# A change to a kernel

A Trainium2 kernel in Tile. Each change is traced through the code before it is run; then its result is given, and at the end why.

## The inputs

From the reference program:

~~~python
D_MODEL = 2048
BATCH = 1
SEQ = 256
DEPTH = 1
D_MIX = D_MODEL
RET_HEADS = 4
RET_DK = 256
RET_DV = 256
RET_CHUNK = 128
ROPE_BASE = 10000.0
NSA_HEADS = 8
NSA_KV_GROUPS = 2
NSA_HPG = NSA_HEADS // NSA_KV_GROUPS
NSA_DH = 128
CMP_LEN = 32
CMP_STRIDE = 16
SEL_LEN = 64
SEL_TOPK = 16
SEL_Q_BLOCK = 64
WIN = 512
WIN_Q_BLOCK = 128
N_BRANCH = 3
REL_BUCKETS = 32
REL_MAX_DIST = 128
D_FF = 5632
EPS = 1e-6
NEG = -1e30
FORCE = 1e4
RET_W = RET_HEADS * RET_DV
NSA_W = NSA_HEADS * NSA_DH
KV_W = NSA_KV_GROUPS * NSA_DH
IN_SPLITS = [RET_HEADS * RET_DK, RET_HEADS * RET_DK, RET_W, RET_W, NSA_W,
             KV_W, KV_W, KV_W, KV_W, KV_W, KV_W, NSA_HEADS * N_BRANCH]
D_IN = sum(IN_SPLITS)
kernel_name = "hymba_retnet_nsa_macaron_block"
_drawn_inputs = setup_inputs
def setup_inputs(seed: int = 0) -> dict:
    key = jax.random.key(seed)
    ks = jax.random.split(key, 24)
    f32 = jnp.float32
    def nrm(k, shape, scale):
        return jax.random.normal(k, shape, f32) * scale
    def gain(k, shape):
        return 1.0 + 0.05 * jax.random.normal(k, shape, f32)
    L, dh = CMP_LEN, NSA_DH
    return {
        "x": nrm(ks[0], (BATCH, SEQ, D_MODEL), 1.0),
        "ffn1_norm": gain(ks[1], (DEPTH, D_MODEL)),
        "ffn1_w1": nrm(ks[2], (DEPTH, D_MODEL, D_FF), D_MODEL ** -0.5),
        "ffn1_w3": nrm(ks[3], (DEPTH, D_MODEL, D_FF), D_MODEL ** -0.5),
        "ffn1_w2": nrm(ks[4], (DEPTH, D_FF, D_MODEL), D_FF ** -0.5),
        "mix_norm": gain(ks[5], (DEPTH, D_MODEL)),
        "w_in": nrm(ks[6], (DEPTH, D_MODEL, D_IN), D_MODEL ** -0.5),
        "ret_gn_gain": gain(ks[7], (DEPTH, RET_W)),
        "cmp_pe_k": nrm(ks[8], (DEPTH, L, dh), 0.1),
        "cmp_w1_k": nrm(ks[9], (DEPTH, L, dh, dh), (L * dh) ** -0.5),
        "cmp_w2_k": nrm(ks[10], (DEPTH, dh, dh), dh ** -0.5),
        "cmp_pe_v": nrm(ks[11], (DEPTH, L, dh), 0.1),
        "cmp_w1_v": nrm(ks[12], (DEPTH, L, dh, dh), (L * dh) ** -0.5),
        "cmp_w2_v": nrm(ks[13], (DEPTH, dh, dh), dh ** -0.5),
        "w_out": nrm(ks[14], (DEPTH, D_MIX, D_MODEL), D_MIX ** -0.5),
        "ffn2_norm": gain(ks[15], (DEPTH, D_MODEL)),
        "ffn2_w1": nrm(ks[16], (DEPTH, D_MODEL, D_FF), D_MODEL ** -0.5),
        "ffn2_w3": nrm(ks[17], (DEPTH, D_MODEL, D_FF), D_MODEL ** -0.5),
        "ffn2_w2": nrm(ks[18], (DEPTH, D_FF, D_MODEL), D_FF ** -0.5),
        "rel_bias": nrm(ks[19], (NSA_HEADS, REL_BUCKETS), 0.5),
        "final_norm": gain(ks[20], (D_MODEL,)),
    }
def setup_inputs(seed=0):
    import zlib
    import numpy as np
    out = dict(_drawn_inputs(seed))
    spreads = {}
    factors = {'ret_gn_gain': 3.027, 'cmp_pe_k': 31.297, 'cmp_pe_v': 3.189, 'ffn2_norm': 3.023}
    for name, (base, spread) in spreads.items():
        noise = np.random.default_rng([zlib.crc32(name.encode()), seed]).standard_normal(out[name].shape)
        drawn = base * np.exp(spread * noise) if base else spread * noise
        out[name] = __import__('jax').numpy.asarray(drawn.astype(out[name].dtype))
    for name, factor in factors.items():
        out[name] = (out[name] * factor).astype(out[name].dtype)
    return out
~~~

## The kernel

This version passes the check below.

~~~python
import numpy as np
import concourse.bass as bass
import concourse.tile as tile
from concourse import mybir
from concourse.masks import make_identity
F32 = mybir.dt.float32
F32R = mybir.dt.float32r
BF16 = mybir.dt.bfloat16
AF = mybir.ActivationFunctionType
ALU = mybir.AluOpType
AX = mybir.AxisListType
P = 128
D = 2048
S = 256
FF = 5632
KT = D // P
FB = FF // P
CH = 4
RH = 4
G = 2
HPG = 4
NCMP = 15
EPS = 1e-6
NEG = -1e30
WMAX = 1120
SCALE = 128 ** -0.5
WARM = 8
def _blocks_a(w, cols):
    n = len(cols)
    out = np.empty((n, 4, P, 4, 256), np.float32)
    for i, c in enumerate(cols):
        out[i] = w[:, c:c + 256].reshape(4, 4, P, 256).transpose(0, 2, 1, 3)
    return out.reshape(n * 4, P, 1024)
def _blocks_b(w, c0, rows=None):
    k = w.shape[0]
    return w[:, c0:c0 + 512].reshape(k // 256, 2, P, 512).transpose(0, 2, 1, 3).reshape(k // 256, P, 1024)
def _chunks(w):
    return np.concatenate([_blocks_b(w, 512 * c) for c in range(CH)])
def _layout(i):
    a = {}
    x = i["x"][0]
    a["x"] = np.ascontiguousarray(x)
    a["xt"] = np.ascontiguousarray(x.T.reshape(KT, P, S).transpose(1, 0, 2))
    for f in ("ffn1", "ffn2"):
        both = np.stack([i[f"{f}_{n}"][0].reshape(KT, P, FB, P) for n in ("w1", "w3")])
        first = both[:, :, :, :2].reshape(2, 8, 2, P, 2, P).transpose(1, 3, 2, 4, 0, 5).reshape(8, P, 1024)
        rest = both[:, :, :, 2:].reshape(2, CH, 4, P, FB - 2, P).transpose(4, 1, 3, 2, 0, 5).reshape(-1, P, 1024)
        a[f"{f}_w13"] = np.concatenate([first, rest])
        a[f"{f}_w2"] = _chunks(i[f"{f}_w2"][0])
    a["gains"] = np.ascontiguousarray(
        np.stack([i[n][0].reshape(KT, P).T for n in ("ffn1_norm", "mix_norm", "ffn2_norm")], axis=1))
    w = i["w_in"][0]
    cols = [5120, 5376, 5632, 6144] + [4096 + 256 * j for j in range(4)]
    for h in range(RH):
        cols += [256 * h, 1024 + 256 * h]
    a["win_a"] = _blocks_a(w, cols)
    vg = np.concatenate([w[:, 5888:6144], w[:, 6656:6680]], axis=1)
    a["win_vg"] = np.ascontiguousarray(vg.reshape(4, 4, P, 280).transpose(0, 2, 1, 3).reshape(4, P, 1120))
    a["win_vw"] = _blocks_a(w, [6400])
    a["win_b"] = np.concatenate([_blocks_b(w, c) for c in (2048, 2560, 3072, 3584)])
    wo = i["w_out"][0]
    a["wout"] = _chunks(np.concatenate([wo[1024:], wo[:1024]]))
    for n in "kv":
        a[f"cw1{n}"] = np.ascontiguousarray(
            i[f"cmp_w1_{n}"][0].reshape(2, 4, 4, P, P).transpose(1, 3, 2, 0, 4).reshape(4, P, 1024))
        a[f"cw2{n}"] = np.ascontiguousarray(i[f"cmp_w2_{n}"][0])
    a["pe"] = np.ascontiguousarray(np.stack([i["cmp_pe_k"][0].T, i["cmp_pe_v"][0].T], axis=1))
    a["gn"] = np.ascontiguousarray(i["ret_gn_gain"][0].reshape(8, P).T)
    a["fin"] = np.ascontiguousarray(i["final_norm"])
    a["relb"] = np.ascontiguousarray(np.tile(i["rel_bias"].T, (3, 1)))
    return a
def _bucket(n):
    n = np.maximum(n, 0)
    nf = np.maximum(n, 1).astype(np.float32)
    large = 16 + (np.log(nf / np.float32(16)) / np.float32(np.log(8.0)) * np.float32(16)).astype(np.int32)
    return np.where(n < 16, n, np.minimum(large, 31))
def _constants():
    import ml_dtypes
    c = {}
    half = 128
    inv = np.float32(10000.0) ** (-np.arange(half, dtype=np.float32) / np.float32(half))
    ang = np.arange(S, dtype=np.float32)[None, :] * inv[:, None].astype(np.float32)
    c["cs"] = np.stack([np.cos(ang), np.sin(ang)], axis=1).astype(np.float32)
    lg = np.log(1.0 - 2.0 ** (-5.0 - np.arange(RH)))
    d = np.arange(S)[None, :] - np.arange(P)[:, None]
    dec = np.where(d >= 0, np.exp(np.maximum(d, 0)[None] * lg[:, None, None]), 0.0) / 16.0
    c["dec"] = np.ascontiguousarray(dec.transpose(1, 0, 2)).astype(np.float32)
    r = np.arange(512) - 256
    oh = np.zeros((97, 512), np.float32)
    for part in range(3):
        oh[32 * part + _bucket(r), np.arange(512)] = (r >= 0)
    oh[96] = np.where(r < 0, NEG, 0.0)
    c["oh"] = np.stack([oh, oh[:, ::-1]], axis=1).astype(ml_dtypes.bfloat16)
    q = np.arange(P)[:, None]
    c["cmask"] = (q >= 16 * np.arange(16)[None, :] + 31).astype(np.float32)
    return c
class Weights:
    LOADS, SPLITS = 4, 2
    def __init__(self, nc, pool, specs):
        self.nc, self.pool, self.specs = nc, pool, specs
        self.raw, self.parts = {}, {}
        self.at = self.loaded = self.split = 0
        self.side = {}
    def pieces(self, j, n, parts):
        m = parts[j] if j < len(parts) else 1
        return [slice(n // m * i, n // m * (i + 1)) for i in range(m)]
    def load(self):
        ap, n = self.specs[self.loaded]
        t = self.pool.tile([P, WMAX], F32, tag="raw", bufs=self.LOADS, name="raw")
        for s in self.pieces(self.loaded, n, (2,)):
            self.nc.sync.dma_start(t[:, s], ap[:, s])
        self.raw[self.loaded] = t
        self.loaded += 1
    def divide(self, after=None):
        j = self.split
        while self.loaded <= j:
            self.load()
        _, n = self.specs[j]
        raw = self.raw.pop(j)
        hi = self.pool.tile([P, WMAX], F32R, tag="hi", bufs=3, name="hi")
        lo = self.pool.tile([P, WMAX], F32R, tag="lo", bufs=3, name="lo")
        for i, s in enumerate(self.pieces(j, n, (4, 4))):
            self.nc.scalar.copy(hi[:, s], raw[:, s])
            self.nc.vector.tensor_tensor(lo[:, s], raw[:, s], hi[:, s].bitcast(F32), op=ALU.subtract)
            if after:
                after(i)
        self.parts[j] = (hi, lo)
        self.split += 1
    def later(self, n, fn):
        self.side.setdefault(self.at + n, []).append(fn)
    def next(self):
        n = len(self.specs)
        while self.split < min(n, self.at + 1 + self.SPLITS):
            self.divide()
        while self.loaded < min(n, self.at + self.LOADS):
            self.load()
        for fn in self.side.pop(self.at, []):
            fn()
        got = self.parts.pop(self.at)
        self.at += 1
        return got
def program(tc, I, out):
    nc = tc.nc
    with (
        tc.tile_pool(name="keep", bufs=1) as keep,
        tc.tile_pool(name="wp", bufs=1) as wp,
        tc.tile_pool(name="st", bufs=2) as st,
        tc.tile_pool(name="ps", bufs=4, space=bass.MemoryType.PSUM) as pp,
        tc.tile_pool(name="dr", bufs=1, space=bass.MemoryType.DRAM) as dr,
    ):
        body(tc, nc, I, out, keep, wp, st, pp, dr)
def body(tc, nc, I, out, keep, wp, st, pp, dr):
    def ps(name):
        return pp.tile([P, 512], F32, tag="ps", name=name)
    def pm(name):
        return pp.tile([P, 512], F32, tag="pm", name=name)
    def tt(o, a, b, op):
        return nc.vector.tensor_tensor(o, a, b, op=op)
    specs = []
    def add(name, idx, n=1024):
        specs.append((I[name][idx], n))
    def add_pair(na, a, nb, b):
        for k in range(3):
            add(na, 4 * a + k)
        for k in range(3):
            add(nb, 4 * b + k)
        add(na, 4 * a + 3)
        add(nb, 4 * b + 3)
    def add_ffn(f):
        for t in range(FB * CH):
            add(f"{f}_w13", t)
        for t in range(CH * 22):
            add(f"{f}_w2", t)
    add_ffn("ffn1")
    add_pair("win_a", 0, "win_a", 1)
    for t in range(8, 16):
        add("win_a", t)
    for j, n in enumerate("kv"):
        for t in range(4):
            add("win_a", 16 + 4 * j + t)
            add(f"cw1{n}", t)
    for t in range(24, 32):
        add("win_a", t)
    for t in range(4):
        add("win_vg", t, 1120)
    for t in range(4):
        add("win_vw", t)
    for t in range(16):
        add("win_b", t)
    for h in range(RH):
        for t in range(8):
            add("win_a", 32 + 8 * h + t)
    for t in range(16, 32):
        add("win_b", t)
    for t in range(32):
        add("wout", t)
    add_ffn("ffn2")
    W = Weights(nc, wp, specs)
    xs = keep.tile([P, 2, D], F32, name="xs")
    ident = keep.tile([P, P], F32, name="ident")
    ones = keep.tile([P, P], F32, name="ones")
    gains = keep.tile([P, 3, KT], F32, name="gains")
    mhalf = keep.tile([P, 16], F32, name="mhalf")
    def xt_tile(x, c, name):
        x.append(keep.tile([P, 4, 2, S], F32R, tag=f"x{c}", name=f"{name}c{c}"))
    def split_x(xt, src, xg, gain, eng=nc.vector):
        eng.tensor_tensor(xg, src, gain[:, :, None].to_broadcast(list(xg.shape)), op=ALU.mult)
        nc.scalar.copy(xt[:, :, 0, :], xg)
        tt(xt[:, :, 1, :], xg, xt[:, :, 0, :].bitcast(F32), ALU.subtract)
    x1 = []
    for c in range(CH):
        xt_tile(x1, c, "x1")
    ss1 = st.tile([P, 2, CH], F32, name="ss1", bufs=1)
    def x1_pieces(j):
        return [slice(0, 1), slice(1, 2)] if j == 0 else [slice(0, 2)]
    def x1_load(landed, j, eng=nc.sync):
        for k in x1_pieces(j):
            eng.dma_start(landed[:, j, k, :], I["xt"][:, 2 * j + k.start:2 * j + k.stop, :])
    def x1_split(landed, j, ks=range(2)):
        for k in ks:
            c, kc = divmod(2 * j + k, 4)
            raw, gain = landed[:, j, k, :], gains[:, 0, 2 * j + k:2 * j + k + 1]
            hi, lo = x1[c][:, kc, 0, :], x1[c][:, kc, 1, :]
            nc.scalar.activation(hi, raw, AF.Copy, scale=gain)
            nc.vector.scalar_tensor_tensor(lo, raw, gain, hi.bitcast(F32), op0=ALU.mult, op1=ALU.subtract)
    nc.vector.memset(ones, 1.0)
    nc.vector.memset(mhalf, -0.5)
    warm = pm("warm")
    for k in range(WARM):
        nc.tensor.matmul(warm[:, :P], ones, ones, start=True, stop=True)
    def first_loads(fp):
        landed = fp.tile([P, KT, S], F32, tag="late", name="landed").rearrange("p (j k) s -> p j k s", k=2)
        nc.scalar.dma_start(gains, I["gains"])
        x1_load(landed, 0, nc.scalar)
        W.load()
        W.load()
        x1_load(landed, 1)
        W.load()
        x1_load(landed, 2)
        W.load()
        for j in range(3, 8):
            x1_load(landed, j)
        x1_split(landed, 0, [0])
        W.divide(lambda i: x1_split(landed, 0, [1]) if i == 1 else None)
        x1_split(landed, 1)
        W.divide()
        for j in range(2, 8):
            W.later(j - 2, lambda j=j: x1_split(landed, j))
        for k in range(2 * CH):
            c, t = divmod(k, 2)
            W.later(1 + k // 2, lambda c=c, t=t: nc.sync.dma_start(
                xs[:, t, 512 * c:512 * c + 512], I["x"][t * P:(t + 1) * P, 512 * c:512 * c + 512]))
            W.later(7 + k // 2, lambda c=c, t=t: sumsq(ss1, t, c))
    make_identity(nc, ident)
    def sumsq(ss, t, c):
        junk = st.tile([P, 512], F32, tag="junk", name="junk", bufs=1)
        nc.scalar.activation(junk, xs[:, t, 512 * c:512 * c + 512], AF.Square, accum_out=ss[:, t, c:c + 1])
    def rsqrt(o, v, n, mul, eng=nc.gpsimd):
        eng.tensor_scalar(o, v, mul, EPS, op0=ALU.mult, op1=ALU.add)
        nc.gpsimd.tensor_tensor(o, o, mhalf[:, :n], op=ALU.pow)
    def norm_start(ss, name):
        tot = st.tile([P, 2], F32, tag="tot", name=name + "t")
        nc.vector.tensor_reduce(tot, ss, axis=AX.X, op=ALU.add)
        rs = st.tile([P, 2], F32, tag="rs", name=name + "s")
        rsqrt(rs, tot, 2, 1.0 / D)
        dg = st.tile([P, 2, P], F32, tag="xg", name=name + "d", bufs=3)
        for t in range(2):
            nc.vector.tensor_scalar(dg[:, t, :], ident, rs[:, t:t + 1], None, op0=ALU.mult)
        return rs, dg
    def norm_row(dg, name):
        pr = ps(name + "p")
        nc.tensor.matmul(pr[:, :S], ones, dg.rearrange("p t s -> p (t s)"), start=True, stop=True)
        R = st.tile([P, S], F32, tag="R", name=name + "R", bufs=1)
        nc.vector.tensor_copy(R, pr[:, :S])
        return R
    def transpose_chunk(norm, x, c, t):
        pt = ps("pt")
        pt3 = pt.rearrange("p (j k) -> p j k", j=4)
        for j in range(4):
            nc.tensor.transpose(pt3[:, j, :], xs[:, t, 512 * c + P * j:512 * c + P * j + P], ident)
        xg = st.tile([P, 4, P], F32, tag="xg", name="xg", bufs=3)
        split_x(x[c][:, :, :, t * P:(t + 1) * P], pt3, xg, gains[:, norm, 4 * c:4 * c + 4])
    def tile_a(x, accs, c):
        hi, lo = (w[:, :1024].rearrange("p (k n) -> p k n", k=4) for w in W.next())
        for k in range(4):
            xk = x[c][:, k]
            for f, acc in enumerate(accs):
                cs = slice(f * P, (f + 1) * P)
                nc.tensor.matmul(acc, hi[:, k, cs], xk.rearrange("p j s -> p (j s)"), start=(c == 0 and k == 0),
                                 stop=False, skip_group_check=True)
                nc.tensor.matmul(acc[:, :S], lo[:, k, cs], xk[:, 0, :], start=False, stop=(c == 3 and k == 3),
                                 skip_group_check=True)
    def close_a(accs, dst):
        for f, acc in enumerate(accs):
            nc.scalar.copy(dst[:, f, :], acc[:, S:])
            tt(dst[:, f, :], acc[:, :S], dst[:, f, :], ALU.add)
    def block_a(x, dst, after=None):
        accs = pm("pa"), pm("pa")
        for c in range(CH):
            tile_a(x, accs, c)
            if after:
                after()
        close_a(accs, dst)
    def pair_a(x, da, db):
        aa, ab = [(pm("pa"), pm("pa")) for _ in range(2)]
        for accs, c in [(aa, 0), (aa, 1), (aa, 2), (ab, 0), (ab, 1), (ab, 2), (aa, 3), (ab, 3)]:
            tile_a(x, accs, c)
        close_a(aa, da)
        close_a(ab, db)
    def unit_b(lhs, ntiles, kper, width, last=None):
        acc = pm("p0"), pm("p1")
        held = 3 if last else 1
        def products(i, parts, t, cs=slice(0, width), o=None):
            hi, lo = (x[:, :kper * width].rearrange("p (k n) -> p k n", k=kper) for x in parts)
            for k in range(kper):
                a, b = lhs(i * kper + k, t)
                first = (i == 0 if o is None else i == ntiles - held) and k == 0
                end = i == ntiles - 1 and k == kper - 1
                to = acc[t][:, cs] if o is None else o
                check = dict(skip_group_check=bool(last))
                nc.tensor.matmul(to, a, hi[:, k, cs], start=first, stop=False, **check)
                nc.tensor.matmul(to, a, lo[:, k, cs], start=False, stop=False, **check)
                nc.tensor.matmul(to, b, hi[:, k, cs], start=False, stop=end, **check)
        for i in range(0, ntiles - held):
            parts = W.next()
            for t in range(2):
                products(i, parts, t)
        kept = []
        for j in range(held):
            kept.append(W.next())
            products(ntiles - held + j, kept[j], 0)
        if not last:
            products(ntiles - 1, kept[0], 1)
            return acc
        half = width // 2
        for j in range(held):
            products(ntiles - held + j, kept[j], 1, slice(0, half))
        last(acc)
        rest = pm("p2")[:, :half]
        for j in range(held):
            products(ntiles - held + j, kept[j], 1, slice(half, width), rest)
        return rest
    def lhs_x(x):
        def f(kt, t):
            c, k = divmod(kt, 4)
            return [x[c][:, k, j, t * P:(t + 1) * P] for j in range(2)]
        return f
    def up_tile(x, kt0, accs):
        nk = 8 // len(accs)
        hi, lo = (w[:, :1024].rearrange("p (k f n) -> p k f n", k=nk, n=P) for w in W.next())
        for k in range(nk):
            kt = kt0 + k
            xk = x[kt // 4][:, kt % 4]
            for f, acc in enumerate(accs):
                nc.tensor.matmul(acc, hi[:, k, f, :], xk.rearrange("p j s -> p (j s)"), start=(kt == 0), stop=False,
                                 skip_group_check=True)
                nc.tensor.matmul(acc[:, :S], lo[:, k, f, :], xk[:, 0, :], start=False, stop=(kt == KT - 1),
                                 skip_group_check=True)
    def ffn(x, get_row, row_at, finish, final=None, first=None):
        with tc.tile_pool(name="ff", bufs=1) as fp:
            hh = fp.tile([P, FB, S], F32R, name="hh")
            hl = [fp.tile([P, FB - KT, S], F32R, name="hl")]
            got = []
            if first:
                first(fp)
            def low(b):
                return hl[0][:, b, :] if b < FB - KT else hl[1][:, b - FB + KT, :]
            def gate(b, acc):
                r = fp.tile([P, 2, S], F32, tag="r", name="r", bufs=2)
                u = fp.tile([P, 2, S], F32, tag="u", name="u", bufs=2)
                for f in range(2):
                    nc.scalar.copy(r[:, f, :], acc[f][:, S:])
                    tt(u[:, f, :], acc[f][:, :S], r[:, f, :], ALU.add)
                def end():
                    tt(u, u, got[0][:, None, :].to_broadcast([P, 2, S]), ALU.mult)
                    nc.scalar.activation(r[:, 0, :], u[:, 0, :], AF.Silu)
                    tt(u[:, 1, :], u[:, 1, :], r[:, 0, :], ALU.mult)
                    nc.scalar.copy(hh[:, b, :], u[:, 1, :])
                    if b == FB - KT:
                        hl.append(fp.tile([P, KT, S], F32R, tag="late", name="hl1"))
                    tt(low(b), u[:, 1, :], hh[:, b, :].bitcast(F32), ALU.subtract)
                if got:
                    end()
                else:
                    W.later(row_at + b - 8, end)
            W.later(row_at, lambda: got.append(get_row()))
            accs = [pm("up") for _ in range(4)]
            for i in range(8):
                up_tile(x, 2 * i, accs)
            gate(0, accs[:2])
            gate(1, accs[2:])
            for b in range(2, FB):
                accs = pm("pu"), pm("pv")
                for c in range(CH):
                    up_tile(x, 4 * c, accs)
                gate(b, accs)
            def lhs_h(kt, t):
                return hh[:, kt, t * P:(t + 1) * P], low(kt)[:, t * P:(t + 1) * P]
            for c in range(CH):
                if final and c == CH - 1:
                    final(unit_b(lhs_h, 22, 2, 512, lambda p: finish(c, p)))
                else:
                    finish(c, unit_b(lhs_h, 22, 2, 512))
    rs = {}
    def first_row():
        rs[0] = norm_start(ss1, "n0")
        return norm_row(rs[0][1], "n0")
    def into(x, ss, norm, scale):
        def f(c, p):
            for t in range(2):
                xc = xs[:, t, 512 * c:512 * c + 512]
                if scale == 1.0:
                    tt(xc, xc, p[t], ALU.add)
                else:
                    nc.vector.scalar_tensor_tensor(xc, p[t], scale, xc, op0=ALU.mult, op1=ALU.add)
                sumsq(ss, t, c)
            if c == CH - 1:
                rs[norm] = norm_start(ss, f"n{norm}")
            for t in range(2):
                W.later(t + 1 + (c == CH - 1), lambda t=t: turn(c, t))
        def turn(c, t):
            if t == 0:
                xt_tile(x, c, f"x{norm + 1}")
            transpose_chunk(norm, x, c, t)
        return f
    oh = keep.tile([97, 2, 512], BF16, name="oh")
    relb = keep.tile([96, 8], F32, name="relb")
    rb = keep.tile([97, 8], BF16, name="rb")
    scr1 = dr.tile([8, 384], F32, name="scr1")
    scr = dr.tile([P, 8, 384], F32, name="scr")
    def bias_rows():
        part = [keep.tile([96, 8], BF16, name=f"part{j}") for j in range(3)]
        for j in range(3):
            nc.vector.tensor_copy(part[j], relb)
            nc.vector.tensor_copy(rb[32 * j:32 * j + 32, :], part[j][32 * j:32 * j + 32, :])
            if j < 2:
                tt(relb, relb, part[j], ALU.subtract)
        nc.vector.memset(rb[96:97, :], 1.0)
        vp = ps("vp")
        nc.tensor.matmul(vp[:8, :], rb, oh[:, 1, :], start=True, stop=True)
        vrow = st.tile([8, 512], F32, tag="junk", name="vrow", bufs=1)
        nc.vector.tensor_copy(vrow[:, :384], vp[:8, :384])
        nc.gpsimd.dma_start(scr1, vrow[:, :384])
    def bias_loads():
        nc.sync.dma_start(relb, I["relb"])
        nc.sync.dma_start(oh, I["oh"])
    W.later(40, bias_loads)
    W.later(60, bias_rows)
    W.later(80, lambda: nc.gpsimd.dma_start(scr, bass.AP(tensor=scr1.tensor, offset=scr1.offset,
                                                         ap=[[0, P], [384, 8], [1, 384]])))
    x2, x3 = [], []
    ss2 = st.tile([P, 2, CH], F32, tag="ss", name="ss2")
    ffn(x1, first_row, 11, into(x2, ss2, 1, 0.5), first=first_loads)
    ss3 = st.tile([P, 2, CH], F32, tag="ss", name="ss3")
    with tc.tile_pool(name="mx", bufs=1) as mp:
        mixer(nc, I, keep, mp, st, scr, oh, rb, ps, W, ident, x2, rs[1][0], lambda: norm_row(rs[1][1], "n1"),
              pair_a, block_a, unit_b, lhs_x(x2), rsqrt, into(x3, ss3, 2, 1.0))
    ss4 = st.tile([P, 2, CH + 2], F32, name="ss4", bufs=1)
    nc.vector.memset(ss4[:, 0, CH:CH + 1], 0.0)
    nc.vector.memset(ss4[:, :, CH + 1:], EPS)
    gb = []
    def finish(c, p):
        if not gb:
            gb.append(keep.tile([P, D], F32, tag="x0", name="gb"))
            nc.sync.dma_start(gb[0], I["fin"].partition_broadcast(P))
        gain = gb[0][:, 512 * c:512 * c + 512]
        for t in range(2):
            cs = slice(512 * c, 512 * c + 512)
            xc = xs[:, t, cs]
            nc.vector.scalar_tensor_tensor(xc, p[t], 0.5, xc, op0=ALU.mult, op1=ALU.add)
            if c < CH - 1:
                square(t, c, cs)
                tt(xc, xc, gain, ALU.mult)
            elif t == 0:
                square(t, c, cs)
                out_rows(t)
            else:
                square(t, c, slice(cs.start, cs.start + 256))
    def square(t, n, cs):
        junk = st.tile([P, 512], F32, tag="junk", name="junk", bufs=1)
        nc.scalar.activation(junk[:, :cs.stop - cs.start], xs[:, t, cs], AF.Square, scale=D ** -0.5,
                             accum_out=ss4[:, t, n:n + 1])
    def out_rows(t):
        tot = st.tile([P, 1], F32, tag="tot", name="n4t")
        nc.vector.tensor_reduce(tot, ss4[:, t, :], axis=AX.X, op=ALU.add)
        r4 = st.tile([P, 1], F32, tag="rs", name="n4s")
        nc.gpsimd.tensor_tensor(r4, tot, mhalf[:, :1], op=ALU.pow)
        xc = xs[:, t, D - 512:]
        tt(xc, xc, gb[0][:, D - 512:], ALU.mult)
        for k in range(CH):
            x = xs[:, t, 512 * k:512 * k + 512]
            if k % 2:
                nc.scalar.activation(x, x, AF.Copy, scale=r4)
            else:
                nc.vector.tensor_scalar(x, x, r4, None, op0=ALU.mult)
            nc.sync.dma_start(out[t * P:(t + 1) * P, 512 * k:512 * k + 512], x)
    def final(p):
        cs = slice(D - 256, D)
        xc = xs[:, 1, cs]
        nc.vector.scalar_tensor_tensor(xc, p, 0.5, xc, op0=ALU.mult, op1=ALU.add)
        square(1, CH, cs)
        out_rows(1)
    ffn(x3, lambda: norm_row(rs[2][1], "n2"), 5, finish, final)
def mixer(nc, I, keep, mp, st, scr, oh, rb, ps, W, ident, x2, rs, get_row, pair_a, block_a, unit_b, lhs, rsqrt, finish):
    later = W.later
    def tt(o, a, b, op):
        return nc.vector.tensor_tensor(o, a, b, op=op)
    def row(r, n):
        return r[:, None, :].to_broadcast([P, n, S])
    cs = mp.tile([P, 2, S], F32, name="cs")
    dec = mp.tile([P, RH, S], F32, name="dec")
    cmask = mp.tile([P, 16], F32, name="cmask")
    pe = mp.tile([P, 2, 32], F32, name="pe")
    gn = mp.tile([P, 8], F32, name="gn")
    w2 = [mp.tile([P, P], F32, name=f"w2{n}") for n in "kv"]
    for t, n in ((pe, "pe"), (cs, "cs"), (w2[0], "cw2k"), (w2[1], "cw2v"), (cmask, "cmask"), (dec, "dec"), (gn, "gn")):
        nc.gpsimd.dma_start(t, I[n])
    bias = mp.tile([P, 8, 272], F32, name="bias")
    bias0 = mp.tile([P, 8, 16], F32, name="bias0")
    diag = bass.AP(tensor=scr.tensor, offset=scr.offset + 127, ap=[[8 * 384 - 1, P], [384, 8], [1, S]])
    nc.gpsimd.dma_start(bias[:, :, 16:], diag)
    def bias_table():
        cp = ps("cp")
        cp4 = cp[:, :256].rearrange("p (t n h) -> p t n h", t=2, n=16)
        for t in range(2):
            for n in range(NCMP):
                c0 = 225 + P * t - 16 * n
                nc.tensor.matmul(cp4[:, t, n, :], oh[:, 0, c0:c0 + P], rb, start=True, stop=True)
        for t, dst in ((0, bias0), (1, bias)):
            nc.vector.memset(dst[:, :, NCMP:16], NEG)
            nc.vector.tensor_copy(dst[:, :, :NCMP], cp4[:, t, :NCMP, :].rearrange("p n h -> p h n"))
    kcat = mp.tile([P, G, 272], F32, name="kcat")
    kw = mp.tile([P, G, S], F32, name="kw")
    vcmp = mp.tile([P, G, P], F32R, name="vcmp")
    wcmp = mp.tile([P, 2, 2, 3, 16], F32R, name="wcmp")
    nq = mp.tile([P, 8, S], F32, tag="nq", name="nq")
    v0 = [mp.tile([P, 2, 256], F32R, name=f"{n}0") for n in ("vs", "vw")]
    v1 = [mp.tile([P, 256], F32, name=f"{n}1") for n in ("vs", "vw")]
    sg = mp.tile([P, 2, 24], F32, name="sg")
    yn = [mp.tile([P, 8, S], F32R, name=n) for n in ("ynh", "ynl")]
    ptc = mp.tile([P, 2, 2, P], F32R, name="ptc")
    nc.gpsimd.memset(vcmp.bitcast(F32), 0.0)
    nc.gpsimd.memset(ptc.bitcast(F32), 0.0)
    nc.gpsimd.memset(kcat[:, :, NCMP:16], 0.0)
    got = []
    later(5, lambda: got.append(get_row()))
    later(11, bias_table)
    kv = mp.tile([P, 2, G, S], F32, tag="t4", name="kv", bufs=3)
    pair_a(x2, kv[:, 0], kv[:, 1])
    R = got[0]
    both = mp.tile([P, 2, 16, 2, 34], F32R, tag="blk", name="blk")
    bh, bl = both[:, :, :, 0], both[:, :, :, 1]
    def blocks(b):
        tt(kv[:, b], kv[:, b], row(R, 2), ALU.mult)
        for src, cols in ((kv[:, b].rearrange("p g s -> p (g s)").rearrange("p (a l) -> p l a", l=16), slice(0, 32)),
                          (pe[:, b, :].rearrange("p (j l) -> p l j", l=16), slice(32, 34))):
            nc.scalar.copy(bh[:, b, :, cols], src)
            tt(bl[:, b, :, cols], src, bh[:, b, :, cols].bitcast(F32), ALU.subtract)
    blocks(0)
    later(2, lambda: blocks(1))
    later(4, lambda: tt(cs, cs, row(R, 2), ALU.mult))
    for dst in (kcat[:, :, 16:], kw):
        block_a(x2, dst)
        tt(dst, dst, row(R, 2), ALU.mult)
    hidT = mp.tile([P, 30], F32, name="hidT")
    hid3 = mp.tile([P, G, 3, 16], F32, name="hid3")
    nc.gpsimd.memset(hid3, 0.0)
    def compress_end(b, ph):
        half = mp.tile([68, 256], F32, tag="L0", name="half", bufs=2)
        nc.vector.tensor_copy(half, ph[:68, :256])
        def turn():
            pt = ps("pht")
            for j in range(2):
                nc.tensor.transpose(pt[:, 68 * j:68 * j + 68], half[:, P * j:P * j + P], ident[:68, :68])
            z = mp.tile([P, 2, 34], F32, tag="z", name="z")
            pt4 = pt[:, :136].rearrange("p (j q a) -> p j q a", j=2, q=2)
            nc.vector.tensor_copy(z, pt4[:, :, 1])
            tt(z, z, pt4[:, :, 0], ALU.add)
            tt(z[:, 0, 32:33], z[:, 0, 32:33], z[:, 1, 33:34], ALU.add)
            a, c = (z[:, j, :32].rearrange("p (g n) -> p g n", g=G) for j in range(2))
            tt(a[:, :, :NCMP], a[:, :, :NCMP], c[:, :, 1:], ALU.add)
            bias_z = z[:, 0, 32:33]
            if b == 0:
                nc.scalar.activation(hidT.rearrange("p (g n) -> p g n", g=G), a[:, :, :NCMP], AF.Silu, bias=bias_z)
            else:
                for k in range(3):
                    nc.scalar.activation(hid3[:, :, k, :NCMP], a[:, :, :NCMP], AF.Silu, bias=bias_z)
        def second():
            po = ps("pcmp")
            if b == 0:
                nc.tensor.matmul(po[:, :30], w2[0], hidT, start=True, stop=True)
                nc.vector.tensor_copy(kcat[:, :, :NCMP], po[:, :30].rearrange("p (g n) -> p g n", g=G))
            else:
                for g in range(G):
                    nc.tensor.matmul(po[:48, g * P:(g + 1) * P], hid3[:, g].rearrange("p k n -> p (k n)"), w2[1],
                                     start=True, stop=True)
                po3 = po[:, :256].rearrange("p (g e) -> p g e", g=G)
                nc.vector.tensor_copy(vcmp[:48], po3[:48])
                tt(vcmp[32:48], po3[32:48], vcmp[32:48].bitcast(F32), ALU.subtract)
        later(1, turn)
        later(3, second)
    ph = [ps("phk"), ps("phv")]
    turns = [(b, i) for b in range(2) for i in range(4)]
    def compress():
        b, i = turns.pop(0)
        hi, lo = (x[:, :1024].rearrange("p (l n) -> p l n", l=4) for x in W.next())
        o = ph[b][:68, :256]
        for l in range(4):
            l0 = 4 * i + l
            blk = both[:, b, l0].rearrange("p q a -> p (q a)")
            nc.tensor.matmul(o, blk, hi[:, l, :], start=(l0 == 0), stop=False)
            nc.tensor.matmul(o, blk, lo[:, l, :], start=False, stop=(l0 == 15))
        if i == 3:
            compress_end(b, ph[b])
    for j in range(4):
        q = nq[:, 2 * j:2 * j + 2, :]
        block_a(x2, q, compress if j < 2 else None)
        nc.vector.scalar_tensor_tensor(q, q, SCALE, row(R, 2), op0=ALU.mult, op1=ALU.mult)
    for j, width in ((0, 280), (1, 256)):
        p = unit_b(lhs, 4, 4, width)
        for t in range(2):
            dst = v1[j] if t else v0[j][:, 0, :]
            nc.vector.tensor_scalar(dst, p[t][:, :256], rs[:, t:t + 1], None, op0=ALU.mult)
            if t == 0:
                nc.vector.scalar_tensor_tensor(v0[j][:, 1, :], p[t][:, :256], rs[:, t:t + 1], dst.bitcast(F32),
                                               op0=ALU.mult, op1=ALU.subtract)
            if j == 0:
                nc.vector.tensor_scalar(sg[:, t, :], p[t][:, 256:280], rs[:, t:t + 1], None, op0=ALU.mult)
    nc.scalar.activation(sg, sg, AF.Exp, scale=-1.0)
    nc.vector.tensor_scalar(sg, sg, 1.0, None, op0=ALU.add)
    nc.vector.reciprocal(sg, sg)
    def attend(h):
        g = h // HPG
        L0 = mp.tile([P, 272], F32, tag="L0", name="L0", bufs=2)
        L1 = mp.tile([P, 528], F32, tag="L1", name="L1", bufs=2)
        mx = mp.tile([P, 2, 3], F32, tag="mx", name="mx", bufs=2)
        sm = mp.tile([P, 2, 3], F32, tag="sm", name="sm", bufs=2)
        cuts = ((L0, (0, 16, 144, 272)), (L1, (0, 16, 272, 528)))
        def scores0():
            p = ps("s0")
            q = nq[:, h, :P]
            nc.tensor.matmul(p[:, :144], q, kcat[:, g, :144], start=True, stop=True)
            nc.tensor.matmul(p[:, 144:272], q, kw[:, g, :P], start=True, stop=True)
            tt(L0[:, :16], p[:, :16], bias0[:, h, :], ALU.add)
            tt(L0[:, 16:].rearrange("p (b k) -> p b k", b=2), p[:, 16:272].rearrange("p (b k) -> p b k", b=2),
               bias[:, h, None, 144:].to_broadcast([P, 2, P]), ALU.add)
            soft(0)
        def scores1():
            p, p2 = ps("s1"), ps("s2")
            q = nq[:, h, P:]
            nc.tensor.matmul(p[:, :272], q, kcat[:, g, :], start=True, stop=True)
            nc.tensor.matmul(p2[:, :256], q, kw[:, g, :], start=True, stop=True)
            tt(L1[:, :272], p[:, :272], bias[:, h, :], ALU.add)
            tt(L1[:, 272:], p2[:, :256], bias[:, h, 16:], ALU.add)
            soft(1)
        def soft(t):
            L, cut = cuts[t]
            nc.vector.tensor_reduce(mx[:, t, 0:1], L[:, :16], axis=AX.X, op=ALU.max, negate=True)
            nc.vector.tensor_reduce(mx[:, t, 1:3], L[:, 16:].rearrange("p (b k) -> p b k", b=2), axis=AX.X,
                                    op=ALU.max, negate=True)
            for b in range(3):
                x = L[:, cut[b]:cut[b + 1]]
                nc.scalar.activation(x, x, AF.Exp, bias=mx[:, t, b:b + 1], accum_out=sm[:, t, b:b + 1])
        def weigh():
            nc.vector.reciprocal(sm, sm)
            tt(sm, sm, sg[:, :, 3 * h:3 * h + 3], ALU.mult)
            xc = mp.tile([P, 2, 16], F32, tag="z", name="xc")
            for t in range(2):
                L, cut = cuts[t]
                for b in range(3):
                    x = L[:, cut[b]:cut[b + 1]]
                    if t == 0 and b == 0:
                        nc.vector.scalar_tensor_tensor(xc[:, 0], x, sm[:, t, b:b + 1], cmask, op0=ALU.mult,
                                                       op1=ALU.mult)
                    elif b == 0:
                        nc.vector.tensor_scalar(xc[:, 1], x, sm[:, t, b:b + 1], None, op0=ALU.mult)
                    else:
                        nc.vector.tensor_scalar(x, x, sm[:, t, b:b + 1], None, op0=ALU.mult)
            wc = wcmp[:, h % 2]
            nc.scalar.copy(wc[:, :, 0::2, :], xc[:, :, None, :].to_broadcast([P, 2, 2, 16]))
            tt(wc[:, :, 1, :], xc, wc[:, :, 0, :].bitcast(F32), ALU.subtract)
        PT0 = mp.tile([P, 2, 2, S], F32R, tag="PT0", name="PT0", bufs=2)
        PT1 = mp.tile([P, 2, P], F32, tag="PT1", name="PT1", bufs=2)
        pc = ptc[:, h % 2]
        def turn():
            a, b = ps("ta"), ps("tb")
            for j, x in enumerate((L0[:, 16:144], L1[:, 16:144], L0[:, 144:], L1[:, 272:400])):
                nc.tensor.transpose(a[:, j * P:(j + 1) * P], x, ident)
            for j, x in enumerate((L1[:, 144:272], L1[:, 400:])):
                nc.tensor.transpose(b[:, j * P:(j + 1) * P], x, ident)
            for t in range(2):
                x = wcmp[:, h % 2, t].bitcast(F32).rearrange("p k n -> p (k n)")
                nc.tensor.transpose(b[:48, (2 + t) * P:(3 + t) * P], x, ident)
            a3 = a.rearrange("p (j q) -> p j q", j=2)
            nc.scalar.copy(PT0[:, 0], a3)
            tt(PT0[:, 1], a3, PT0[:, 0].bitcast(F32), ALU.subtract)
            nc.scalar.copy(PT1, b[:, :256].rearrange("p (j q) -> p j q", j=2))
            nc.vector.tensor_copy(pc[:48], b[:48, 256:].rearrange("p (j q) -> p j q", j=2))
        def values():
            o = ps("o")[:, :S]
            d = slice(g * P, (g + 1) * P)
            def mm(v, p, q0, start=False, stop=False):
                nc.tensor.matmul(o[:, q0:], v, p, start=start, stop=stop, skip_group_check=True)
            for j in range(2):
                for q, k in ((0, 0), (0, 1), (1, 0)):
                    mm(v0[j][:, q, d], PT0[:, k, j, :], 0, start=(j == q == k == 0))
            mm(vcmp[:, g, :], pc.rearrange("p j q -> p (j q)"), 0)
            mm(v1[0][:, d], PT1[:, 0, :], P)
            mm(v1[1][:, d], PT1[:, 1, :], P, stop=True)
            nc.scalar.copy(yn[0][:, h, :], o)
            tt(yn[1][:, h, :], o, yn[0][:, h, :].bitcast(F32), ALU.subtract)
        t0 = 2 + 6 * h
        later(t0, scores0)
        later(t0 + 1, scores1)
        later(t0 + 3, weigh)
        later(t0 + 5, turn)
        later(t0 + 7, values)
    for h in range(8):
        attend(h)
    vr = mp.tile([P, 2, 1024], F32, name="vr")
    for c in range(2):
        p = unit_b(lhs, 8, 2, 512)
        for t in range(2):
            nc.scalar.activation(vr[:, t, 512 * c:512 * c + 512], p[t], AF.Copy, scale=rs[:, t:t + 1])
    y = mp.tile([P, 2048], F32, tag="blk", name="y").rearrange("p (t e) -> p t e", t=2)
    def retain(h):
        qk = mp.tile([P, 2, 2, S], F32, tag="t4", name="qk", bufs=3)
        def rotate(i):
            p = qk[:, i]
            ab = mp.tile([P, 2, 2, S], F32, tag="t4", name="ab", bufs=3)
            tt(ab[:, 0], p, row(cs[:, 0], 2), ALU.mult)
            tt(ab[:, 1], p, row(cs[:, 1], 2), ALU.mult)
            tt(qk[:, i, 0], ab[:, 0, 0], ab[:, 1, 1], ALU.subtract)
            tt(qk[:, i, 1], ab[:, 0, 1], ab[:, 1, 0], ALU.add)
        sT = mp.tile([P, 384], F32, tag="sT", name="sT", bufs=2)
        def decay():
            p = ps("sT")
            for k in range(2):
                nc.tensor.matmul(p[:, :256], qk[:, 1, k, :P], qk[:, 0, k, :], start=(k == 0), stop=(k == 1))
            for k in range(2):
                nc.tensor.matmul(p[:, 256:384], qk[:, 1, k, P:], qk[:, 0, k, P:], start=(k == 0), stop=(k == 1))
            tt(sT[:, :256], p[:, :256], dec[:, h, :], ALU.mult)
            tt(sT[:, 256:], p[:, 256:384], dec[:, h, :P], ALU.mult)
        def values():
            p = ps("yr")
            e = slice(256 * h, 256 * h + 256)
            nc.tensor.matmul(p[:, :256], sT[:, :P], vr[:, 0, e], start=True, stop=True)
            nc.tensor.matmul(p[:, 256:], sT[:, P:256], vr[:, 0, e], start=True, stop=False)
            nc.tensor.matmul(p[:, 256:], sT[:, 256:], vr[:, 1, e], start=False, stop=True)
            mv = st.tile([P, 2, 2], F32, tag="mv", name="mv")
            for t in range(2):
                bn = st.tile([P, 6], F32, tag="bn", name="bn")
                nc.vector.bn_stats(bn, p[:, 256 * t:256 * t + 256])
                nc.vector.bn_aggr(mv[:, t, :], bn)
            r = st.tile([P, 2], F32, tag="gr", name="gr")
            rsqrt(r, mv[:, :, 1], 2, 1.0)
            for t in range(2):
                nc.vector.tensor_scalar(y[:, t, e], p[:, 256 * t:256 * t + 256], mv[:, t, 0:1], r[:, t:t + 1],
                                        op0=ALU.subtract, op1=ALU.mult)
        block_a(x2, qk[:, 0])
        rotate(0)
        block_a(x2, qk[:, 1])
        later(1, lambda: rotate(1))
        later(3, decay)
        later(5, values)
    for h in range(RH):
        retain(h)
    yr = []
    def gate(c, p):
        if c == 0:
            both = mp.tile([P, 2, 4, S], F32R, tag="nq", name="yr0")
        else:
            both = keep.tile([P, 2, 4, S], F32R, tag="x3", name="yr1")
        yr.append([both[:, 0], both[:, 1]])
        for t in range(2):
            s = mp.tile([P, 512], F32, tag="L1", name="gs", bufs=2)
            nc.scalar.activation(s, p[t], AF.Silu, scale=rs[:, t:t + 1])
            yc = y[:, t, 512 * c:512 * c + 512]
            tt(yc, yc, s, ALU.mult)
    def gate_turn(c, j0):
        pt = ps("yt")
        for j in range(2):
            for t in range(2):
                e = 512 * c + P * (j0 + j)
                nc.tensor.transpose(pt[:, S * j + P * t:S * j + P * t + P], y[:, t, e:e + P], ident)
        for j in range(2):
            gain = gn[:, 4 * c + j0 + j:4 * c + j0 + j + 1]
            src = pt[:, S * j:S * j + S]
            hi, lo = (x[:, j0 + j, :] for x in yr[c])
            nc.scalar.activation(hi, src, AF.Copy, scale=gain)
            nc.vector.scalar_tensor_tensor(lo, src, gain, hi.bitcast(F32), op0=ALU.mult, op1=ALU.subtract)
    for c in range(2):
        gate(c, unit_b(lhs, 8, 2, 512))
        later(1, lambda c=c: gate_turn(c, 0))
        later(2, lambda c=c: gate_turn(c, 2))
    def lhs_y(kt, t):
        ts = slice(t * P, (t + 1) * P)
        if kt < 8:
            return yn[0][:, kt, ts], yn[1][:, kt, ts]
        c, k = divmod(kt - 8, 4)
        return yr[c][0][:, k, ts], yr[c][1][:, k, ts]
    for c in range(CH):
        finish(c, unit_b(lhs_y, 8, 2, 512))
def kernel(**inputs):
    import concourse.bacc as bacc
    from concourse.bass_utils import run_bass_kernel_spmd
    arrays = {k: np.ascontiguousarray(v) for k, v in {**_layout(inputs), **_constants()}.items()}
    nc = bacc.Bacc("TRN2", target_bir_lowering=False, num_devices=1)
    I = {k: nc.dram_tensor(f"in_{k}", v.shape, mybir.dt.from_np(v.dtype), kind="ExternalInput").ap()
         for k, v in arrays.items()}
    out = nc.dram_tensor("out_y", (S, D), F32, kind="ExternalOutput").ap()
    with tile.TileContext(nc) as tc:
        program(tc, I, out)
    r = run_bass_kernel_spmd(nc, [{f"in_{k}": v for k, v in arrays.items()}], core_ids=[0])
    return np.asarray(r.results[0]["out_y"]).reshape(1, S, D)
~~~

## The check

Each version is built for the chip and then run in the instruction-level simulator with its race detector on. The run must end, and the outputs must be finite and agree with the reference within bounds. A version can fail by a data race, a semaphore race, a deadlock, NaN or inf, wrong values, a read of memory that it has not written, or a refusal by the build. The simulator fills memory that was never written with NaN and refuses most reads of bytes that still belong to an earlier tile. Tile gives a tile its slot at its first write; tiles of one tag take their slots in the order in which the code first writes them, while other ready work may be reordered; a deadlock over slots is found when the kernel is built.

## Change 1, to the kernel above

~~~diff
--- before.py
+++ after.py
@@ -1,3 +1,4 @@
+from contextlib import ExitStack, contextmanager
 import numpy as np
 import concourse.bass as bass
 import concourse.tile as tile
@@ -47,8 +48,8 @@
         rest = both[:, :, :, 2:].reshape(2, CH, 4, P, FB - 2, P).transpose(4, 1, 3, 2, 0, 5).reshape(-1, P, 1024)
         a[f"{f}_w13"] = np.concatenate([first, rest])
         a[f"{f}_w2"] = _chunks(i[f"{f}_w2"][0])
-    a["gains"] = np.ascontiguousarray(
-        np.stack([i[n][0].reshape(KT, P).T for n in ("ffn1_norm", "mix_norm", "ffn2_norm")], axis=1))
+    gains = np.stack([i[n][0].reshape(KT, P).T for n in ("ffn1_norm", "mix_norm", "ffn2_norm")], axis=1)
+    a["x0"] = np.concatenate([gains.reshape(P, 3 * KT), a["xt"][:, 0, :]], axis=1)
     w = i["w_in"][0]
     cols = [5120, 5376, 5632, 6144] + [4096 + 256 * j for j in range(4)]
     for h in range(RH):
@@ -96,19 +97,26 @@
     return c
 class Weights:
     LOADS, SPLITS = 4, 2
-    def __init__(self, nc, pool, specs):
-        self.nc, self.pool, self.specs = nc, pool, specs
+    def __init__(self, tc, nc, pool, specs):
+        self.tc, self.nc, self.pool, self.specs = tc, nc, pool, specs
+        self.last = []
         self.raw, self.parts = {}, {}
         self.at = self.loaded = self.split = 0
         self.side = {}
     def pieces(self, j, n, parts):
         m = parts[j] if j < len(parts) else 1
         return [slice(n // m * i, n // m * (i + 1)) for i in range(m)]
-    def load(self):
+    @contextmanager
+    def behind(self):
+        with ExitStack() as stack:
+            for i in self.last:
+                stack.enter_context(self.tc.issue_after(i.ins))
+            yield
+    def load(self, first=None):
         ap, n = self.specs[self.loaded]
         t = self.pool.tile([P, WMAX], F32, tag="raw", bufs=self.LOADS, name="raw")
-        for s in self.pieces(self.loaded, n, (2,)):
-            self.nc.sync.dma_start(t[:, s], ap[:, s])
+        for i, s in enumerate(self.pieces(self.loaded, n, (2, 2))):
+            (first if first and i == 0 else self.nc.sync).dma_start(t[:, s], ap[:, s])
         self.raw[self.loaded] = t
         self.loaded += 1
     def divide(self, after=None):
@@ -120,8 +128,10 @@
         hi = self.pool.tile([P, WMAX], F32R, tag="hi", bufs=3, name="hi")
         lo = self.pool.tile([P, WMAX], F32R, tag="lo", bufs=3, name="lo")
         for i, s in enumerate(self.pieces(j, n, (4, 4))):
-            self.nc.scalar.copy(hi[:, s], raw[:, s])
-            self.nc.vector.tensor_tensor(lo[:, s], raw[:, s], hi[:, s].bitcast(F32), op=ALU.subtract)
+            with self.behind():
+                a = self.nc.scalar.copy(hi[:, s], raw[:, s])
+                b = self.nc.vector.tensor_tensor(lo[:, s], raw[:, s], hi[:, s].bitcast(F32), op=ALU.subtract)
+            self.last = [a, b]
             if after:
                 after(i)
         self.parts[j] = (hi, lo)
@@ -195,7 +205,7 @@
     for t in range(32):
         add("wout", t)
     add_ffn("ffn2")
-    W = Weights(nc, wp, specs)
+    W = Weights(tc, nc, wp, specs)
     xs = keep.tile([P, 2, D], F32, name="xs")
     ident = keep.tile([P, P], F32, name="ident")
     ones = keep.tile([P, P], F32, name="ones")
@@ -211,50 +221,55 @@
     for c in range(CH):
         xt_tile(x1, c, "x1")
     ss1 = st.tile([P, 2, CH], F32, name="ss1", bufs=1)
-    def x1_pieces(j):
-        return [slice(0, 1), slice(1, 2)] if j == 0 else [slice(0, 2)]
-    def x1_load(landed, j, eng=nc.sync):
-        for k in x1_pieces(j):
-            eng.dma_start(landed[:, j, k, :], I["xt"][:, 2 * j + k.start:2 * j + k.stop, :])
-    def x1_split(landed, j, ks=range(2)):
+    def x1_load(landed, j, ks=slice(0, 2)):
+        nc.sync.dma_start(landed[:, j, ks, :], I["xt"][:, 2 * j + ks.start:2 * j + ks.stop, :])
+    def x1_split(landed, first, j, ks=range(2)):
         for k in ks:
             c, kc = divmod(2 * j + k, 4)
-            raw, gain = landed[:, j, k, :], gains[:, 0, 2 * j + k:2 * j + k + 1]
+            raw, gain = landed[:, j, k, :], first[:, 2 * j + k:2 * j + k + 1]
             hi, lo = x1[c][:, kc, 0, :], x1[c][:, kc, 1, :]
-            nc.scalar.activation(hi, raw, AF.Copy, scale=gain)
-            nc.vector.scalar_tensor_tensor(lo, raw, gain, hi.bitcast(F32), op0=ALU.mult, op1=ALU.subtract)
+            with W.behind():
+                a = nc.scalar.activation(hi, raw, AF.Copy, scale=gain)
+                b = nc.vector.scalar_tensor_tensor(lo, raw, gain, hi.bitcast(F32), op0=ALU.mult, op1=ALU.subtract)
+            W.last = [a, b]
     nc.vector.memset(ones, 1.0)
     nc.vector.memset(mhalf, -0.5)
     warm = pm("warm")
     for k in range(WARM):
         nc.tensor.matmul(warm[:, :P], ones, ones, start=True, stop=True)
     def first_loads(fp):
-        landed = fp.tile([P, KT, S], F32, tag="late", name="landed").rearrange("p (j k) s -> p j k s", k=2)
-        nc.scalar.dma_start(gains, I["gains"])
-        x1_load(landed, 0, nc.scalar)
-        W.load()
-        W.load()
+        both = fp.tile([P, 3 * KT + KT * S], F32, tag="late", name="landed")
+        landed = both[:, 3 * KT:].rearrange("p (j k s) -> p j k s", k=2, s=S)
+        head, first = both[:, :3 * KT + S], both[:, :KT]
+        nc.sync.dma_start(head, I["x0"])
+        nc.vector.tensor_copy(gains, head[:, :3 * KT].rearrange("p (n k) -> p n k", n=3))
+        x1_load(landed, 0, slice(1, 2))
+        W.load(nc.scalar)
         x1_load(landed, 1)
         W.load()
         x1_load(landed, 2)
         W.load()
-        for j in range(3, 8):
-            x1_load(landed, j)
-        x1_split(landed, 0, [0])
-        W.divide(lambda i: x1_split(landed, 0, [1]) if i == 1 else None)
-        x1_split(landed, 1)
+        x1_load(landed, 3)
+        W.load()
+        x1_load(landed, 4)
+        x1_split(landed, first, 0, [0])
+        W.divide(lambda i: x1_split(landed, first, 0, [1]) if i == 1 else None)
+        x1_split(landed, first, 1)
         W.divide()
+        for j in range(5, 8):
+            W.later(j - 4, lambda j=j: x1_load(landed, j))
         for j in range(2, 8):
-            W.later(j - 2, lambda j=j: x1_split(landed, j))
+            W.later(j - 2, lambda j=j: x1_split(landed, first, j))
         for k in range(2 * CH):
             c, t = divmod(k, 2)
-            W.later(1 + k // 2, lambda c=c, t=t: nc.sync.dma_start(
+            W.later(2 + k // 2, lambda c=c, t=t: nc.sync.dma_start(
                 xs[:, t, 512 * c:512 * c + 512], I["x"][t * P:(t + 1) * P, 512 * c:512 * c + 512]))
-            W.later(7 + k // 2, lambda c=c, t=t: sumsq(ss1, t, c))
+            W.later(6 + k // 2, lambda c=c, t=t: sumsq(ss1, t, c))
     make_identity(nc, ident)
     def sumsq(ss, t, c):
         junk = st.tile([P, 512], F32, tag="junk", name="junk", bufs=1)
-        nc.scalar.activation(junk, xs[:, t, 512 * c:512 * c + 512], AF.Square, accum_out=ss[:, t, c:c + 1])
+        with W.behind():
+            nc.scalar.activation(junk, xs[:, t, 512 * c:512 * c + 512], AF.Square, accum_out=ss[:, t, c:c + 1])
     def rsqrt(o, v, n, mul, eng=nc.gpsimd):
         eng.tensor_scalar(o, v, mul, EPS, op0=ALU.mult, op1=ALU.add)
         nc.gpsimd.tensor_tensor(o, o, mhalf[:, :n], op=ALU.pow)
~~~

### Trace

1. Inventory, in diff order.
- Import of `ExitStack, contextmanager`.
- `_layout`: `a["gains"]` goes; `a["x0"]` holds the gains beside `a["xt"][:, 0, :]`.
- `Weights.__init__`: takes `tc`, adds `last`.
- `behind()`: enters `issue_after` for each entry of `last`.
- `load(first)`: tag `raw`, two pieces for blocks 0 and 1, and the first piece may go on another queue.
- `divide`: both split instructions are traced inside `behind()`, then `last` is replaced.
- `W = Weights(tc, ...)`.
- `x1_load`/`x1_split`: new arguments; the split joins the chain.
- `first_loads`: tag `late` grows to `3 * KT + KT * S` floats; loads are reordered, and j = 5..7 are deferred.
- `xs` loads move to 2..5, `sumsq` to 6..9, and `sumsq` is traced in `behind()`.

2. Host array. `gains` is stacked on axis 1 from three `[128, 16]` arrays, giving `[128, 3, 16]`; `reshape(P, 48)` puts norm 0 in columns 0..15. `a["xt"]` is assigned above it, and its slice is `[128, 256]`. `x0` is therefore `[128, 304]` float32. The only device read of `I["gains"]` was the removed `nc.scalar.dma_start(gains, I["gains"])`; the mixer's list names pe, cs, cw2k, cw2v, cmask, dec and gn. No missing key remains.

3. Views of the landed tile. `both` has 48 + 4096 = 4144 floats. `head` is columns 0..303, matching `x0`. `landed` starts at column 48; 4096 = 8 x 2 x 256, so the rearrange is exact. `landed[:, 0, 0, :]` is columns 48..303, precisely the x part of `head`. `x1_load(landed, 0, slice(1, 2))` writes columns 304..559 from `xt[:, 1:2, :]`, shape `[128, 1, 256]` on both sides. For j = 7 the columns are 48 + 3584 to 4143, the tile's last. Every byte is written once, with none missing.

4. Gains. `first[:, 2 * j + k:...]` has 16 columns, index 0..15, equal to the old `gains[:, 0, ...]`. Later norms read `gains[:, norm, ...]` in `transpose_chunk`. Who writes `gains`? `nc.vector.tensor_copy(gains, head[:, :3 * KT].rearrange(...))`, `[128, 3, 16]` from `[128, 3, 16]`, SBUF to SBUF on VectorE, legal, and traced after the head load. That write closes the moved read.

5. Space. Growth is 192 bytes in `late`. In bytes per partition: keep is about 16384 + 512 + 512 + 192 + 64 + 32768 + 2048 + about 160 = 52640. The weight pool is 10 x 4480 = 44800. The small pool is about 9700 (xg 6144, junk 2048, R 1024, rest small). The ffn pool is 45056 + 28672 + 16576 + 4096 + 4096 = 98496. The sum is about 205,640. The Trainium skill puts the usable part at about 208 KiB, or 212,992. Over 7 KB stays free; the mixer's pool is unchanged.

6. Weight loads. Four `W.load` calls make `loaded` 4, filling the 4 slots of `raw`. Block 0 goes as columns 0..511 on the scalar queue and 512..1023 on sync; disjoint bytes, with the readers' waits generated from both writes. Are two issuing queues a hazard? The Trainium skill (DMA: Bandwidth & Descriptors) leaves DMAs of different issuers unordered, but nothing here relies on their order. Both are ordinary copies on HWDGE engines. The divide of block 0 reads quarters, each inside one half.

7. Deferred x loads. `at` is 0 at registration. Loads of j = 5, 6, 7 are traced at 1, 2, 3; their splits, at `j - 2`, at 3, 4, 5. The splits of j = 2, 3, 4 at 0, 1, 2 use loads made up front. `up_tile` number i reads K tiles 2i and 2i+1, i.e. j = i, after `W.next()` at i: i = 2 follows the split at 0, i = 5 the split at 3, i = 7 the split at 5. No read precedes its writer in the trace. `hl1`, the next tile of `late`, comes at b = 28, long after the last split.

8. `xs` and the sum of squares. k = 0..7 loads at 2,2,3,3,4,4,5,5. `sumsq` runs at 6,6,...,9,9. `first_row` runs at 11. Column c is loaded 4 steps before its square, and `ss1` is fully written by 9. `junk` has one buffer, each tile having just one writer before the next.

9. Does the chain of `behind()` make a cycle? Each edge goes from a newly traced instruction to one traced before it: piece 1 to piece 0, block n to block n-1, an x split to the last divide. `issue_after` acts on the engine of the given instruction only, so the scalar copy follows the scalar copy and the vector subtract the vector subtract. Edges alone cannot close a loop.

10. Can the edges close one together with slot waits? `hi` and `lo` have 3 slots. At `next()` with `at` = a, block a+2 is divided and takes the slot of a-1, whose matmuls were traced before this call. First trips: two divides before the ffn, the third at `at` = 0 into a free slot; at 1, block 3 needs block 0's matmuls, traced by `up_tile` 0. They need x pieces j = 0, already traced and earlier in the chain. A middle trip in the mixer: `unit_b` with `held` = 1 traces both `products` calls before the next `next()`. Last trip: `held` = 3 keeps three blocks over three calls, but only in `final`, where `min(n, ...)` stops all divides. Every slot wait points backward, so trace order is a valid schedule, and the chains only forbid reordering. `sumsq` after a divide waits on an earlier trace entry likewise. No deadlock follows.

11. Can a NoSync edge hide a needed wait? That needs a data dependence between the same two instructions. Consecutive scalar copies write disjoint `hi` quarters; consecutive vector subtracts write disjoint `lo` parts; the subtract's read of `hi` crosses engines, where the edge is not added. `sumsq` touches junk, xs and ss, none of them written by a divide, and `sumsq` itself never enters `last`. Data waits keep their own edges.

12. The objects. `last` holds return values of `copy`, `activation`, `tensor_tensor` and `scalar_tensor_tensor`, with `.ins` passed on. Whether each returns an object with `.ins` is not printed; no line speaks against it. The empty `last` at the first x split gives an empty stack. `sumsq` refers to `W`, built before it is called.

13. Weighing. Numbers match the old values: same gains, same x, same splits. The riskiest new access is the read of `landed[:, 0, 0, :]` and `first` through one packed load, closed by `nc.sync.dma_start(head, I["x0"])` with matching columns. The riskiest structural item is the chain, closed by all edges and slot waits pointing backward. The forecast is a pass, with residual doubt on how the builder treats the nested edges.

Verdict before the run: it passes the check (chance of passing: 88 in 100).

### Result

The version passed the check.

## Why change 1 passed

A near version deadlocked:

~~~text
DeadlockException: Deadlock detected!
Tile x1c0_74 (needed by I-122, InstActivation from kernel.py::235) is waiting for a slot of tag 'x0' of pool 'keep' (bufs=1); all of that tag's slots are held by x0_72.
Tile raw_182 (needed by I-183, InstDMACopy from kernel.py::119) is waiting for a slot of tag 'raw' (without tag= or offset=, a tile's tag is its name) of pool 'wp' (bufs=4); all of that tag's slots are held by raw_108, raw_112, raw_116, raw_119.
If the tiles on a line above must be live at the same time, raise bufs= for their tag or give some of them another tag.
  line 827, in kernel: with tile.TileContext(nc) as tc:
~~~

From that version to this one (the hunks that bear on the fault; one other is left out):

~~~diff
--- before.py
+++ after.py
@@ -210,6 +210,5 @@
     ident = keep.tile([P, P], F32, name="ident")
     ones = keep.tile([P, P], F32, name="ones")
-    x0 = keep.tile([P, 3 * KT + S], F32, name="x0")
-    gains = x0[:, :3 * KT].rearrange("p (n k) -> p n k", n=3)
+    gains = keep.tile([P, 3, KT], F32, name="gains")
     mhalf = keep.tile([P, 16], F32, name="mhalf")
     def xt_tile(x, c, name):
@@ -225,10 +224,8 @@
     def x1_load(landed, j, ks=slice(0, 2)):
         nc.sync.dma_start(landed[:, j, ks, :], I["xt"][:, 2 * j + ks.start:2 * j + ks.stop, :])
-    def x1_split(landed, j, ks=range(2)):
+    def x1_split(landed, first, j, ks=range(2)):
         for k in ks:
             c, kc = divmod(2 * j + k, 4)
-            raw, gain = landed[:, j, k, :], gains[:, 0, 2 * j + k:2 * j + k + 1]
-            if j == k == 0:
-                raw = x0[:, 3 * KT:]
+            raw, gain = landed[:, j, k, :], first[:, 2 * j + k:2 * j + k + 1]
             hi, lo = x1[c][:, kc, 0, :], x1[c][:, kc, 1, :]
             with W.behind():
@@ -242,6 +239,9 @@
         nc.tensor.matmul(warm[:, :P], ones, ones, start=True, stop=True)
     def first_loads(fp):
-        landed = fp.tile([P, KT, S], F32, tag="late", name="landed").rearrange("p (j k) s -> p j k s", k=2)
-        nc.sync.dma_start(x0, I["x0"])
+        both = fp.tile([P, 3 * KT + KT * S], F32, tag="late", name="landed")
+        landed = both[:, 3 * KT:].rearrange("p (j k s) -> p j k s", k=2, s=S)
+        head, first = both[:, :3 * KT + S], both[:, :KT]
+        nc.sync.dma_start(head, I["x0"])
+        nc.vector.tensor_copy(gains, head[:, :3 * KT].rearrange("p (n k) -> p n k", n=3))
         x1_load(landed, 0, slice(1, 2))
         W.load(nc.scalar)
~~~

The easiest place to break was where the packed head lives, since `gains` is still read in `transpose_chunk` for norms 1 and 2. The message states the default rule: "without tag= or offset=, a tile's tag is its name".

In the near version `keep.tile([P, 3 * KT + S], F32, name="x0")` therefore took tag `x0` of pool `keep` with one slot. That is the tag `xt_tile` forms as `tag=f"x{c}"` for c = 0. The head load filled the slot as `x0_72`. `x1c0_74`, first written by the activation I-122, then waited for its release. The release needs the later `gains` reads in `transpose_chunk`, the first of which follow the first output products of FFN1, which need x1: a cycle. I-122 itself also reads `x0[:, 3 * KT:]`. The line on `raw_182` is likely a consequence: the divides behind that split never free the four `raw` slots.

The passing version gives the long-lived part its own name, `gains = keep.tile([P, 3, KT], F32, name="gains")`, filled by `nc.vector.tensor_copy(gains, ...)`. The head sits in the ffn pool under `tag="late"`. Its readers are that copy and the splits, the last at `later` step 5, so the slot is free before `hl1` at b = 28.

On a chip. No chip run of this version is shown, and a pass in the simulator leaves that open.

The trace in hindsight. The forecast was right. Steps 3, 4 and 7 carry it: exact columns, `gains` copied out of the head, `late` released before `hl1`. No step compared names and tags in `keep`, the hazard the near version hit.

Step 10 is false in "`min(n, ...)` stops all divides": at `at` = n-3, the first held call, `split` is n-1 and min(n, n) = n, so block n-1 is still divided. It takes the slot of n-4, whose matmuls are already traced, so nothing breaks. Its "two divides before the ffn" is also wrong: both run inside `ffn`, in `first_loads`, before the first `up_tile`.

Step 12 rested on unseen builder behaviour. The pass shows that the build accepts the `.ins` objects and the nested edges, and that the pools fit; it does not confirm the exact byte total of step 5.

To carry over. When a change adds a tile without `tag=` to a one-buffer pool, compare its name with every tag formed there, f-strings included. If they meet, check that the first tile's last reader does not depend on the second tile.
